# A change to a kernel

A Trainium2 kernel in raw Bass for eight cores. Each change is traced through the code before it is run; then its result is given, and at the end why.

## The inputs

From the reference program:

~~~python
D_MODEL = 1024
BATCH = 8
SEQ = 2048
DEPTH = 4
FOX_HEAD_DIM = 64
FOX_WIDTH = D_MODEL // 2
N_FOX_HEADS = FOX_WIDTH // FOX_HEAD_DIM
CONV_WIDTH = D_MODEL // 2
CONV_KERNEL = 3
N_MEM_HEADS = 4
MEM_HEAD_DIM = 128
MEM_WIDTH = N_MEM_HEADS * MEM_HEAD_DIM
MEM_TOKENS = 256
D_FF = -(-(8 * D_MODEL) // (3 * 256)) * 256
Q_BLOCK = 128
EPS = 1e-6
IN_SPLITS = (FOX_WIDTH, FOX_WIDTH, FOX_WIDTH, N_FOX_HEADS, CONV_WIDTH, CONV_WIDTH, CONV_WIDTH, D_MODEL, D_MODEL)
IN_WIDTH = sum(IN_SPLITS)
kernel_name = "fox_shortconv_gated_hybrid"
def setup_inputs(seed: int = 0) -> dict:
    key = jax.random.key(seed)
    ks = jax.random.split(key, 24)
    L, D = DEPTH, D_MODEL
    def w(k, shape, fan_in):
        return jax.random.normal(k, shape, jnp.float32) * (fan_in ** -0.5)
    def gain(k, shape):
        return 1.0 + 0.05 * jax.random.normal(k, shape, jnp.float32)
    return {
        "x": jax.random.normal(ks[0], (BATCH, SEQ, D), jnp.float32),
        "mem": jax.random.normal(ks[1], (BATCH, MEM_TOKENS, D), jnp.float32),
        "norm_mix": gain(ks[2], (L, D)),
        "w_in": w(ks[3], (L, D, IN_WIDTH), D),
        "b_f": 2.0 + 0.5 * jax.random.normal(ks[4], (L, N_FOX_HEADS), jnp.float32),
        "q_gain": gain(ks[5], (L, FOX_HEAD_DIM)),
        "k_gain": gain(ks[6], (L, FOX_HEAD_DIM)),
        "conv_w": w(ks[7], (L, CONV_KERNEL, CONV_WIDTH), CONV_KERNEL),
        "w_up_a": w(ks[8], (L, FOX_WIDTH, D), FOX_WIDTH),
        "w_up_b": w(ks[9], (L, CONV_WIDTH, D), CONV_WIDTH),
        "w_o": w(ks[10], (L, D, D), 2 * D),
        "norm_mem_q": gain(ks[11], (L, D)),
        "norm_mem_kv": gain(ks[12], (L, D)),
        "w_cq": w(ks[13], (L, D, MEM_WIDTH), D),
        "w_ckv": w(ks[14], (L, D, 2 * MEM_WIDTH), D),
        "cq_gain": gain(ks[15], (L, MEM_HEAD_DIM)),
        "ck_gain": gain(ks[16], (L, MEM_HEAD_DIM)),
        "w_co": w(ks[17], (L, MEM_WIDTH, D), MEM_WIDTH),
        "norm_ffn": gain(ks[18], (L, D)),
        "w_gu": w(ks[19], (L, D, 2 * D_FF), D),
        "w_down": w(ks[20], (L, D_FF, D), D_FF),
    }
~~~

## The kernel

This version passes the check below. Parts that the changes do not touch are left out, as marked.

~~~python
import numpy as np
# ... lines 2 to 8 stand in the diff
F32 = mybir.dt.float32
BF16 = mybir.dt.bfloat16
AF = mybir.ActivationFunctionType
ALU = mybir.AluOpType
D = 1024
T = 2048
DEPTH = 4
# ... lines 16 to 23 left out
PV_N = 196
# ... lines 25 to 36 left out
        for pr in range(4):
# ... lines 38 to 40 left out
def _host_pvec(inp):
    pv = np.zeros((128, PV_N), np.float32)
# ... lines 43 to 60 left out
def _host_panels(inp):
    w_in, ck = _rows(inp["w_in"], 8), _rows(inp["w_ckv"], 8)
# ... lines 63 to 66 left out
    out = {
        "qkv": [cols(w_in, [i * 512 + p * 128 for i in range(3)], 128) for p in range(4)],
        "conv": [cols(w_in, [1544 + i * 512 + c * 128 for i in range(3)], 128) for c in range(4)],
        "gate": [np.concatenate([cols(w_in, [3080 + m * 128, 4104 + m * 128], 128), cols(uab, [m * 128, D + m * 128], 128)],
# ... lines 71 to 73 left out
        "ck": [cols(ck, [n * 256], 256) for n in range(2)],
        "cv": [cols(ck, [512 + n * 256], 256) for n in range(2)],
        "co": [cols(co, [n * 512], 512) for n in range(2)],
        "gu": [cols(gu, [c * 128, DFF + c * 128], 128) for c in range(22)],
# ... lines 78 to 84 stand in the diff
        self.nc, self.es = nc, es
        self.sems, self.n, self.count_at = {}, {}, {}
    def mark(self, name, *key, by=1):
        if name not in self.sems:
            self.sems[name] = self.es.enter_context(self.nc.semaphore("s_" + name))
        self.n[name] = self.n.get(name, 0) + by
        self.count_at[(name,) + key] = self.n[name]
        return self.sems[name], by
    def restart(self):
        self.n = {}
class Inst:
    def then_inc(self, sem, by):
        return self
# ... lines 98 to 102 left out
class Queue:
    def __init__(self, e, points):
        self.e, self.points, self.counting, self.come = e, points, isinstance(e, Counting), {}
    def wait_ge(self, name, *key):
        if self.counting:
            return
        v = self.points.count_at[(name,) + key]
        if self.come.get(name, 0) < v:
            self.e.wait_ge(self.points.sems[name], v)
            self.come[name] = v
    def free(self, place):
        for point in place[1]:
            self.wait_ge(*point)
        return place[0]
# ... lines 117 to 132 stand in the diff
    l: int
    a: tuple
    r: dict
class Weights:
    def __init__(self, add, order):
        self.add, self.order, self.next = add, order, 0
        self.busy, self.free_at = [False] * NW, [None] * NW
        self.cursor, self.at, self.used = 0, {}, []
    def pump(self):
        while self.next < len(self.order):
# ... lines 143 to 147 left out
            before = []
# ... lines 149 to 156 left out
    def need(self, l, what, *a):
        key = (l, what) + a
        if key not in self.used:
            self.used.append(key)
        if not self.order:
            return 0
        assert key in self.at, ("no place for a panel before its use", key, self.busy, self.order[self.next])
        return self.at[key]
# ... lines 165 to 171 stand in the diff
def plan(order=()):
    out = []
    bank_free = {}
    def add(kind, l, a, **res):
        out.append(Unit(kind, l, a, res))
    W = Weights(add, order)
# ... lines 178 to 228 stand in the diff
        for m in range(8):
            proj(l, 0, m, tb, W.need(l, "wo", m // 2, tb // 2), b6)
            if tb % 2 == 1 and m % 2 == 1:
                W.release(("pe_out", l, 0, m, tb), l, "wo", m // 2, tb // 2)
    def co(l, tb, m0, m1):
        for m in range(m0, m1):
            proj(l, 1, m, tb, W.need(l, "co", m // 4, tb // 2), b6)
            if tb % 2 == 1 and m % 4 == 3:
                W.release(("pe_out", l, 1, m, tb), l, "co", m // 4, tb // 2)
    def down(l, part, tbs, again):
        for mp in range(4):
            w = W.need(l, "down", part * 4 + mp, again)
            for m in (2 * mp, 2 * mp + 1):
                for tb in tbs:
                    proj(l, 2 + part, m, tb, w, b8)
            W.release(("pe_out", l, 2 + part, m, tb), l, "down", part * 4 + mp, again)
            yield
    def ffn(l, c, tb, again, last):
        add("ffn", l, (c, tb), w=W.need(l, "gu", c, again), Bg=b8.take(("act_silu", l, c, tb)),
            Bu=b8.take(("dve_act", l, c, tb)), t=tmp.take(("dve_act", l, c, tb)))
        if last:
# ... lines 250 to 268 stand in the diff
    def cqs(l, half):
        for n in range(half * 8, half * 8 + 9):
            if n < half * 8 + 8:
                h = n % 4
                add("mq1", l, (n,), w=W.need(l, "cq", h // 2, half), B=b6.take(("dve_mq", l, n)), q=sq.take(("pe_mqst", l, n)))
                if n % 8 == 5 or n % 8 == 7:
                    W.release(("pe_mq", l, n), l, "cq", h // 2, half)
# ... lines 276 to 281 left out
    def steps(l, half, others):
# ... lines 283 to 288 left out
        for _ in others:
            pass
    def run(pieces, n=1):
        for _ in range(n):
            next(pieces, None)
    W.pump()
    for tb in range(4):
# ... lines 296 to 378 stand in the diff
                for tb in (2 * half, 2 * half + 1):
                    add("gate", l, (m, tb), w=w, Bga=b6.take(("act_ga", l, m, tb)), Bua=b6.take(("dve_ma", l, m, tb)),
                        Bgb=b6.take(("act_gb", l, m, tb)), Bub=b6.take(("dve_mb", l, m, tb)),
                        ta=tmp.take(("dve_merge", l, m, tb)), tb=tmp.take(("dve_merge", l, m, tb)))
                    if tb % 2 == 1:
                        W.release(("pe_ub", l, m, tb), l, "gate", m, half)
                    yield
        kv = memkv(l)
        for n, _ in enumerate(gates_of(0)):
            if n >= 2:
                run(kv)
        for _ in kv:
# ... lines 391 to 443 left out
        for _ in e:
# ... lines 445 to 451 left out
        for _ in down(l, 0, (0, 1, 2, 3), 0):
# ... lines 453 to 456 left out
        for _ in down(l, 1, (0, 1), 0):
# ... lines 458 to 466 left out
        for _ in d:
# ... lines 468 to 470 left out
    if not order:
        return plan(tuple(W.used))
    return out
def build():
    nc = bass.Bass("TRN2", target_bir_lowering=False)
    x_d = nc.dram_tensor("x", [4, 128, 8, 512], F32, kind="ExternalInput").ap()
# ... lines 477 to 483 stand in the diff
    with ExitStack() as es:
        def sb(name, shape, dt):
            return es.enter_context(nc.sbuf_tensor(name, shape, dt))
        hT = sb("hT", [128, 8, T], F32)
        uT = sb("uT", [128, 8, T], BF16)
        KV = sb("KV", [128, 24576], BF16)
        WS = sb("WS", [128, NW * 1024], BF16)
        tmp = sb("tmp", [128, 4, 512], F32)
        PT = sb("PT", [128, 4, 2, 512], BF16)
        PS = sb("PS", [128, 2, 2, 512], BF16)
        sq = sb("sq", [128, 2, 512], BF16)
# ... lines 495 to 506 stand in the diff
        K = [KV[:, s * 2048:(s + 1) * 2048] for s in range(2)]
        V = [KV[:, 4096 + s * 2048:4096 + (s + 1) * 2048].rearrange("p (i c) -> p i c", c=128) for s in range(2)]
        MERGED = KV[:, 0:8192].rearrange("p (c t) -> p c t", c=8)
        QA = KV[:, 8192:16384].rearrange("p (c t) -> p c t", c=4)
        COUT = KV[:, 16384:24576].rearrange("p (c t) -> p c t", c=4)
        ACTT = KV[:, 0:22528].rearrange("p (c t) -> p c t", c=11)
        XBf = XB[:, :, :].rearrange("p a b -> p (a b)").bitcast(BF16)
        KMT = XBf[:, 0:1024].rearrange("p (h t) -> p h t", h=4)
# ... lines 515 to 520 stand in the diff
            return slice(tb * 512, (tb + 1) * 512)
        def panel(w, cols, off, kc, n):
            return WS[:, w * 1024:w * 1024 + cols].rearrange("p (k n) -> p k n", k=kc)[:, :, off:off + n]
        pts = Points(nc, es)
        mark = pts.mark
        units = plan()
        loads, qbank = {}, {}
        LAST = (3, 3, 7)
        def tensor_program(pe):
            def proj(b, wv, rhs, nk, u_of, *done):
# ... lines 531 to 534 left out
                i.then_inc(*mark(*done))
            def loaded(w):
                pe.wait_ge(f"dma_w{w}", *loads[w])
            for u in units:
# ... lines 539 to 541 left out
                elif k == "norm_b":
                    w, tb = a
                    b = pe.free(r["B"])
                    for n in range(4):
                        pe.wait_ge("dve_nsum", l, w, tb, n // 2)
                        i = pe.e.matmul(ps[:, b, :], lhsT=ONESD, rhs=PT[:, normp[(l, w, tb)][n // 2 * 2], n % 2, :], start=n == 0,
                                        stop=n == 3)
                    i.then_inc(*mark("pe_nst", l, w, tb))
# ... lines 550 to 559 stand in the diff
                    b = pe.free(r["B"])
                    loaded(r["w"])
                    proj(b, panel(r["w"], 3072, which * 128, 8, 128), lambda c: uT[:, c, tbs(tb)], 8, (l, 0, tb), "pe_qk", l, *a)
                elif k == "qk_b":
                    b = pe.free(r["B"])
                    pe.wait_ge("act_qsq", l, *a)
                    pe.e.matmul(ps[:, b, :], lhsT=BD64, rhs=sq[:, qsq[(l,) + a], :], start=True,
                                stop=True).then_inc(*mark("pe_qst", l, *a))
                elif k == "v":
# ... lines 569 to 578 left out
                    i.then_inc(*mark("pe_v", l, pr, g))
                elif k == "score":
                    pr, j, ii = a
                    for w in (0, 1):
                        pe.wait_ge("dve_qk", l, pr, j, w)
# ... lines 584 to 587 left out
                    for n in range(2):
                        i = 2 * ii + n
                        c0 = 128 * max(i - 4 * j, 0)
                        b = pe.free(r["B"][n])
                        for hh in range(2):
                            h = slice(64 * hh, 64 * hh + 64)
                            pe.e.matmul(ps[:, b + hh, c0:512], lhsT=K[pr % 2][h, i * 128:(i + 1) * 128],
                                        rhs=QA[h, pr, j * 512 + c0:(j + 1) * 512], start=True, stop=False)
                    for n in range(2):
                        c0 = 128 * max(2 * ii + n - 4 * j, 0)
                        for hh in range(2):
                            g = slice(64 * n + 32 * hh, 64 * n + 32 * hh + 32)
                            i = pe.e.matmul(ps[:, r["B"][n][0] + hh, c0:512], lhsT=L[g, pr, ii, :],
                                            rhs=R[g, j * 512 + c0:(j + 1) * 512], start=False, stop=True, tile_position=(64 * n + 32 * hh, 0))
# ... lines 602 to 613 stand in the diff
                        c0 = 128 * max(i - 4 * j, 0)
                        pe.wait_ge("dve_v", l, pr, i // 4)
                        if diag:
                            pe.wait_ge("pool_mask", l, *a, n)
                        else:
# ... lines 619 to 626 stand in the diff
                    elif diag:
                        c0 = 128 * (2 * ii - 4 * j)
                        parts = [(PT[:, p[0], :, :], c0, c0 + 128), (PS[:, s, :, :], c0 + 128, 512)]
                    if s is not None:
                        pe.wait_ge("dve_ps", l, *a)
# ... lines 632 to 640 stand in the diff
                    loaded(r["w"])
                    proj(b, panel(r["w"], 3072, (256, 0, 128)[n], 8, 128), lambda kk: uT[:, kk, tbs(tb)], 8, (l, 0, tb),
                         "pe_conv", l, *a)
                elif k == "gate":
# ... lines 645 to 647 left out
                    for bank, c0, k0, nk, src, done in (("Bga", 0, 0, 8, uT, "pe_ga"), ("Bua", 0, 8, 4, QA, "pe_ua"),
                                                        ("Bgb", 128, 0, 8, uT, "pe_gb"), ("Bub", 128, 8, 4, COUT, "pe_ub")):
                        b = pe.free(r[bank])
                        if src is QA:
                            pe.wait_ge("dve_fin", l, 3, tb)
                        elif src is COUT:
                            pe.wait_ge("dve_cout", l, 3, tb)
                        proj(b, wv[:, k0:k0 + nk, c0:c0 + 128], lambda kk: src[:, kk, tbs(tb)], nk, None, done, l, m, tb)
                elif k == "out":
# ... lines 657 to 659 left out
                    if o == 0:
                        pe.wait_ge("dve_merge", l, 7, tb)
                        wv, src, sl = panel(r["w"], 2048, m % 2 * 128, 8, 128), MERGED, tbs(tb % 2)
                    elif o == 1:
                        pe.wait_ge("dve_mo", l, tb * 4 + 3)
                        wv, src, sl = panel(r["w"], 2048, m % 4 * 128, 4, 128), COUT, tbs(tb)
                    else:
                        pe.wait_ge("dve_act", l, PARTS[o - 2][0] + 10, tb)
                        wv, src, sl = panel(r["w"], 2816, m % 2 * 128, 11, 128), ACTT, tbs(tb)
# ... lines 669 to 684 left out
                elif k == "memk_b":
# ... lines 686 to 688 left out
                    pe.e.matmul(ps[:, b, 0:256], lhsT=ONES128, rhs=sq[:, qsq[(l, h)], 0:256], start=True,
                                stop=True).then_inc(*mark("pe_mkst", l, h))
                elif k == "memv":
                    vh, i = a
# ... lines 693 to 698 left out
                    m.then_inc(*mark("pe_mv", l, vh, i))
# ... lines 700 to 711 left out
                elif k == "mq3":
# ... lines 713 to 716 left out
                    pe.wait_ge("dve_mk", l, h)
# ... lines 718 to 721 left out
                elif k == "mq4":
# ... lines 723 to 727 left out
                    pe.wait_ge("act_mv", l, 1, 1)
# ... lines 729 to 733 left out
                    pe.e.matmul(ps[:, b, :], lhsT=ONE1, rhs=PS[:, s, 0, :], start=True, stop=True).then_inc(*mark("pe_mo", l, n))
# ... lines 735 to 740 left out
        def scalar_program(act):
            def fn(out, in_, func, *done, **kw):
                act.e.activation(out=out, in_=in_, func=func, **kw).then_inc(*mark(*done))
# ... lines 744 to 748 left out
            for u in units:
# ... lines 750 to 767 left out
                elif k == "f":
                    tb, = a
                    t = tmp[0:8, act.free(r["t"]), :]
                    act.wait_ge("pe_f", l, tb)
                    fn(t, ps[0:8, r["B"][0], :], AF.Exp, "act_fe", l, tb, bias=pv2[0:8, 8 + l:9 + l], scale=-1.0)
                    act.wait_ge("act_fe", l, tb)
                    fn(t, t, AF.Ln, "act_fl", l, tb, bias=pv2[0:8, 13:14], scale=1.0)
# ... lines 775 to 783 stand in the diff
                    rsqrt(tmp[:, t, :], r["B"][0], 512, "act_qrs", l, *a)
# ... lines 785 to 801 stand in the diff
                elif k == "conv" and a[2] == 0:
                    c, tb, _ = a
                    g = act.free(r["g"])
                    act.wait_ge("pe_conv", l, *a)
                    fn(tmp[:, g, :], ps[:, r["B"][0], :], AF.Copy, "act_cc", l, c, tb)
# ... lines 807 to 825 left out
                elif k == "memk_b":
                    h, = a
                    t = act.free(r["t"])
                    act.wait_ge("pe_mkst", l, h)
                    rsqrt(tmp[:, t, 0:256], r["B"][0], 256, "act_mk", l, h)
                elif k == "memv":
                    vh, i = a
                    act.wait_ge("dve_cout", l, 3, 3)
                    act.wait_ge("pe_mv", l, vh, i)
# ... lines 835 to 866 left out
        def vector_program(dve):
# ... lines 868 to 877 left out
            for u in units:
                k, l, a, r = u.kind, u.l, u.a, u.r
                if k == "norm_a":
                    w, tb = a
                    p = [q[0] for q in r["p"]]
                    for n in range(2):
                        dve.wait_ge("act_nsq", l, w, tb, 2 * n + 1)
                        dve.e.tensor_tensor(out=PT[:, p[2 * n], :, :], in0=PT[:, p[2 * n], :, :], in1=PT[:, p[2 * n + 1], :, :],
                                            op=ALU.add).then_inc(*mark("dve_nsum", l, w, tb, n))
# ... lines 887 to 900 left out
                elif k == "f":
                    tb, = a
                    t, c = tmp[0:8, r["t"][0], :], tmp[0:8, dve.free(r["c"]), :]
# ... lines 904 to 906 left out
                    dve.e.tensor_tensor_scan(out=c, data0=t, data1=t, initial=0.0 if tb == 0 else sm[0:8, tb - 1:tb],
                                             op0=ALU.add, op1=ALU.max).then_inc(*mark("dve_scan", l, tb))
                    dve.wait_ge("dve_scan", l, tb)
# ... lines 910 to 919 stand in the diff
                        if n < 2:
# ... lines 921 to 926 stand in the diff
                        dve.wait_ge("pe_out", l - 1, 3, 7, 3)
                    if which == 1 and pr > 1:
# ... lines 929 to 935 stand in the diff
                    pr, g = a
                    if l:
                        dve.wait_ge("pe_out", l - 1, 3, 7, 3)
                    if pr > 1:
                        dve.wait_ge("pe_pv", l, pr - 2, 3, 7)
# ... lines 941 to 947 stand in the diff
                    c0 = 128 * (2 * ii + 1 - 4 * j) if diag else 0
                    dve.wait_ge("pool_mask" if diag else "act_exp", l, *a, 1)
                    dve.e.tensor_tensor(out=PS[:, s, :, c0:512], in0=PT[:, p[0], :, c0:512], in1=PT[:, p[1], :, c0:512],
                                        op=ALU.add).then_inc(*mark("dve_ps", l, *a))
                elif k == "fin":
                    pr, j = a
                    dve.wait_ge("act_fin", l, *a)
                    dve.e.tensor_tensor(out=QA[:, pr, tbs(j)], in0=ps[:, 4, :], in1=tmp[:, r["t"][0], :],
                                        op=ALU.mult).then_inc(*mark("dve_fin", l, *a))
                elif k == "conv":
                    c, tb, n = a
                    w0, w1, w2 = (pcol(PV_CONV + (l * 3 + i) * 4 + c) for i in range(3))
                    if n == 1:
                        x, before = r["x"]
# ... lines 962 to 966 left out
                        else:
                            dve.wait_ge("dve_cz", l, c, tb - 1)
                            dve.e.tensor_copy(out=XB[:, x, 0:2], in_=XB[:, before, 512:514]).then_inc(*mark("dve_xb0", l, c, tb))
                        dve.wait_ge("act_cc", l, c, tb)
                        dve.wait_ge("pe_conv", l, *a)
                        dve.e.tensor_tensor(out=XB[:, x, 2:514], in0=ps[:, r["B"][0], :], in1=tmp[:, r["g"][0], :],
                                            op=ALU.mult).then_inc(*mark("dve_cz", l, c, tb))
                        y = tmp[:, dve.free(r["y"]), :]
                        dve.wait_ge("dve_xb0", l, c, tb)
                        dve.wait_ge("dve_cz", l, c, tb)
# ... lines 977 to 979 left out
                        dve.e.scalar_tensor_tensor(out=y, in0=XB[:, x, 1:513], scalar=w1, in1=y, op0=ALU.mult,
                                                   op1=ALU.add).then_inc(*mark("dve_y", l, c, tb, 1))
                        dve.wait_ge("dve_y", l, c, tb, 1)
                        dve.e.scalar_tensor_tensor(out=y, in0=XB[:, x, 2:514], scalar=w2, in1=y, op0=ALU.mult,
                                                   op1=ALU.add).then_inc(*mark("dve_y", l, c, tb, 2))
                    elif n == 2:
                        dve.wait_ge("dve_y", l, c, tb, 2)
                        dve.wait_ge("pe_conv", l, *a)
                        dve.e.tensor_tensor(out=COUT[:, c, tbs(tb)], in0=ps[:, r["B"][0], :], in1=tmp[:, r["y"][0], :],
                                            op=ALU.mult).then_inc(*mark("dve_cout", l, c, tb))
                elif k == "gate":
# ... lines 991 to 998 left out
                    if tb < 2:
                        dve.wait_ge("pe_pv", l, *LAST)
# ... lines 1001 to 1004 left out
                    dve.e.tensor_tensor(out=MERGED[:, m, tbs(tb % 2)], in0=ta, in1=tb_,
                                        op=ALU.add).then_inc(*mark("dve_merge", l, m, tb))
                elif k == "out":
# ... lines 1008 to 1011 left out
                    dve.e.tensor_tensor(out=hT[:, m, tbs(tb)], in0=ps[:, r["B"][0], :], in1=hT[:, m, tbs(tb)],
                                        op=ALU.add).then_inc(*mark("dve_res", l, o, m, tb))
# ... lines 1014 to 1022 left out
                elif k == "memk_b":
                    h, = a
                    dve.wait_ge("act_mk", l, h)
                    dve.e.scalar_tensor_tensor(out=KMT[:, h, :], in0=ps[:, qbank[(l, h)], 0:256], scalar=pcol(PV_CKG + l),
                                               in1=tmp[:, r["t"][0], 0:256], op0=ALU.mult, op1=ALU.mult).then_inc(*mark("dve_mk", l, h))
                elif k == "mq2":
# ... lines 1029 to 1032 left out
                    dve.e.scalar_tensor_tensor(out=QA[:, h, tbs(tb)], in0=ps[:, qbank[(l, "m", n)], :], scalar=pv2[:, 4 + l:5 + l],
                                               in1=tmp[:, r["t"][0], :], op0=ALU.mult, op1=ALU.mult).then_inc(*mark("dve_mq", l, n))
                elif k == "mq3":
# ... lines 1036 to 1038 left out
                    dve.e.tensor_tensor(out=PS[:, s, 0, :], in0=PT[:, p, 0, :], in1=PT[:, p, 1, :],
                                        op=ALU.add).then_inc(*mark("dve_mps", l, n))
# ... lines 1041 to 1044 left out
                    dve.e.tensor_tensor(out=COUT[:, h, tbs(tb)], in0=ps[:, r["Bo"][0], :], in1=tmp[:, r["t"][0], :],
                                        op=ALU.mult).then_inc(*mark("dve_mo", l, n))
                elif k == "ffn":
# ... lines 1048 to 1054 left out
                    if 8 <= c < 11:
                        dve.wait_ge("pe_out", l, 1, 7, 3)
                    if c >= 11:
                        dve.wait_ge("pe_out", l, 2, 7, tb)
# ... lines 1059 to 1078 stand in the diff
                            c0 = 128 * (2 * ii + n - 4 * j)
                            pm = PT[:, ptile[(l,) + a][n], :, c0:c0 + 128]
                            pool.wait_ge("act_exp", l, *a, n)
                            pool.e.affine_select(out=pm, in_=pm, pattern=[[0, 2], [1, 128]], compare_op=ALU.is_ge, fill=0.0,
                                                 base=0, channel_multiplier=-1).then_inc(*mark("pool_mask", l, *a, n))
        def sync_program(sp):
            for dst, src in ((cbf, cbf_d), (pv, pv_d)):
                sp.e.dma_start(out=dst[:, :], in_=src[:, :]).then_inc(*mark("sp_const", by=16))
            for u in units:
# ... lines 1088 to 1100 stand in the diff
                    sp.wait_ge("dve_L")
                    sp.wait_ge("dve_R")
                    for g in range(4):
                        rows = ct_d[l].rearrange("h t n -> (h t) n")
                        sp.e.dma_start(out=R[32 * g:32 * g + 24, tbs(tb)], in_=rows[:, tbs(tb)]).then_inc(*mark(f"sp_lr{tb}", l, by=16))
                        for pr in range(4):
                            keys = ct_d[l, 2 * pr + g % 2, :, tbs(tb)].rearrange("t (i two s) -> t i two s", two=2, s=128)
# ... lines 1108 to 1114 stand in the diff
                    o, m, tb = a
# ... lines 1116 to 1122 stand in the diff
        pts.restart()
        block = es.enter_context(nc.Block())
        block.sync(lambda e: sync_program(Queue(e, pts)))
# ... lines 1126 to 1149 left out
~~~

## The check

Each version is built for the chip and then run in the instruction-level simulator with its race detector on. The run must end, and the outputs must be finite and agree with the reference within bounds. A version can fail by a data race, a semaphore race, a deadlock, NaN or inf, wrong values, a read of memory that it has not written, or a refusal by the build. The simulator fills memory that was never written with NaN and refuses most reads of bytes that still belong to an earlier tile. The race detector takes semaphore waits and drains, with what follows from them, as order. Queue order serves between TensorE's matmuls and transposes, except in the row-tile case below; on another engine it does not order a compute instruction's write after an earlier compute instruction's read, whatever the distance. It also counts as data races, when nothing orders them, two engines on one PSUM bank and 32-partition quadrant, reads included; two matmuls from different row tiles of one tiling mode into one bank and quadrant; and two Pool instructions in which different Q7 cores both read or both write the same 16 partitions, the cores being counted from each operand's start partition. A wait on an engine's compute instruction covers its earlier compute instructions. Most reads of SBUF or PSUM bytes last written under another tensor's name are refused, padding included.

## Change 1, to the kernel above

~~~diff
--- before.py
+++ after.py
@@ -2,7 +2,6 @@
 import ml_dtypes
 from contextlib import ExitStack
 from dataclasses import dataclass
-from itertools import islice
 import concourse.bass as bass
 import concourse.mybir as mybir
 from concourse.bass_utils import run_bass_kernel_spmd
@@ -78,7 +77,7 @@
         "down": [cols(dn[:, :, c0:c0 + n, :], [mp * 256], 256) for c0, n in PARTS for mp in range(4)],
     }
     out = {k: np.ascontiguousarray(np.stack(v, axis=1), dtype=np.float32) for k, v in out.items()}
-    out["wf"] = np.ascontiguousarray(w_in[..., 1536:1544].reshape(DEPTH, 128, 64), dtype=np.float32)
+    out["wf"] = np.ascontiguousarray(w_in[..., 1536:1544].transpose(1, 0, 2, 3).reshape(128, DEPTH * 64), dtype=np.float32)
     return out
 class Points:
     def __init__(self, nc, es):
@@ -117,16 +116,15 @@
 class Ring:
     def __init__(self, places, freed=None):
         self.places, self.i, self.freed = places, 0, {} if freed is None else freed
-    def take(self, free_at):
+    def take(self, *free_at):
         p = self.places[self.i % len(self.places)]
         self.i += 1
         parts = p if isinstance(p, tuple) else (p,)
         before = []
         for q in parts:
-            if q in self.freed and self.freed[q] not in before:
-                before.append(self.freed[q])
+            before += [point for point in self.freed.get(q, ()) if point not in before]
             self.freed[q] = free_at
-        return (parts[0] if isinstance(p, tuple) else p), before
+        return parts[0], before
 @dataclass
 class Unit:
     kind: str
@@ -165,7 +163,7 @@
     def release(self, point, l, what, *a):
         if not self.order:
             return
-        s = self.at[(l, what) + a]
+        s = self.at.pop((l, what) + a)
         for q in range(s, s + PANELS[what][2]):
             self.busy[q], self.free_at[q] = False, point
         self.pump()
@@ -178,51 +176,64 @@
     b8 = Ring(list(range(8)), bank_free)
     b6 = Ring(list(range(6)), bank_free)
     mpair = Ring([(6, 7)], bank_free)
+    mkv = Ring([6, 7], bank_free)
     spair = Ring([(0, 1), (2, 3)], bank_free)
-    qx, yx = Ring([6], bank_free), Ring([7], bank_free)
-    proj_x, proj_y = [b8], [b8]
+    xy = Ring([6, 7], bank_free)
+    pj = [b8]
     obank, dbank = Ring([4], bank_free), Ring([5], bank_free)
-    tmp, sq, pt, psum, xb = Ring([0, 1, 2, 3]), Ring([0, 1]), Ring([0, 1, 2, 3]), Ring([0, 1]), Ring([0, 1])
+    tiles = {}
+    tmp, tr, tg, ty = Ring([0, 1, 2, 3], tiles), Ring([0, 1], tiles), Ring([2], tiles), Ring([3], tiles)
+    sq, pt, psum, xb, raw = Ring([0, 1]), Ring([0, 1, 2, 3]), Ring([0, 1]), Ring([0, 1]), Ring([0, 1])
     def norm_a(l, w, tb):
         add("norm_a", l, (w, tb), p=[pt.take(("pe_nst", l, w, tb)) for _ in range(4)])
     def norm_b(l, w, tb, banks):
         add("norm_b", l, (w, tb), B=banks.take(("act_rl", l, w, tb)), t=tmp.take(("dve_u", l, w, tb, 7)))
     def f(l, tb):
-        add("f", l, (tb,), B=proj_y[0].take(("act_fe", l, tb)), t=tmp.take(("dve_scan", l, tb)), c=tmp.take(("dve_ct", l, tb)))
+        add("f", l, (tb,), B=pj[0].take(("act_fe", l, tb)), t=tmp.take(("dve_scan", l, tb)), c=tmp.take(("dve_ct", l, tb)),
+            s=[psum.take((f"sp_ct{tb}", l)) for _ in range(2)])
+    uses = {}
+    def used_qkv(l, pr, point):
+        uses[(l, pr)] = uses.get((l, pr), 0) + 1
+        if uses[(l, pr)] == 12:
+            W.release(point, l, "qkv", pr)
     def qk_a(l, pr, tb, which):
-        add("qk_a", l, (pr, tb, which), w=W.need(l, "qkv", pr), B=proj_x[0].take(("dve_qk", l, pr, tb, which)),
-            q=sq.take(("pe_qst", l, pr, tb, which)))
-        if (tb, which) == (3, 1):
-            W.release(("pe_qk", l, pr, 3, 1), l, "qkv", pr)
+        add("qk_a", l, (pr, tb, which), w=W.need(l, "qkv", pr), B=pj[0].take(("dve_raw", l, pr, tb, which)),
+            q=sq.take(("pe_qst", l, pr, tb, which)), x=raw.take(("dve_qk", l, pr, tb, which)))
+        used_qkv(l, pr, ("pe_qk", l, pr, tb, which))
     def qk_b(l, pr, tb, which):
-        add("qk_b", l, (pr, tb, which), B=proj_y[0].take(("act_qrsl", l, pr, tb, which)),
-            t=tmp.take(("dve_qk", l, pr, tb, which)))
+        add("qk_b", l, (pr, tb, which), B=pj[0].take(("act_qrsl", l, pr, tb, which)),
+            t=tr.take(("dve_qk", l, pr, tb, which)))
     def v(l, pr, g):
-        add("v", l, (pr, g), w=W.need(l, "qkv", pr), B=proj_y[0].take(("dve_v", l, pr, g)))
+        add("v", l, (pr, g), w=W.need(l, "qkv", pr), B=pj[0].take(("dve_v", l, pr, g)))
+        used_qkv(l, pr, ("pe_v", l, pr, g))
     gs = {}
     def conv(l, c, tb, n):
         w = W.need(l, "conv", c)
         if n == 0:
-            gs[0] = tmp.take(("dve_cz", l, c, tb))
-            add("conv", l, (c, tb, n), w=w, B=proj_y[0].take(("act_cc", l, c, tb)), g=gs[0])
+            gs[0] = tg.take(("dve_cz", l, c, tb))
+            add("conv", l, (c, tb, n), w=w, B=pj[0].take(("act_cc", l, c, tb)), g=gs[0])
         elif n == 1:
-            gs[1], x = tmp.take(("dve_cout", l, c, tb)), xb.take(None)[0]
-            add("conv", l, (c, tb, n), w=w, B=proj_y[0].take(("dve_cz", l, c, tb)), g=gs[0], y=gs[1], x=(x, 1 - x))
+            gs[1], x = ty.take(("dve_cout", l, c, tb)), xb.take()[0]
+            add("conv", l, (c, tb, n), w=w, B=pj[0].take(("dve_cz", l, c, tb)), g=gs[0], y=gs[1], x=(x, 1 - x))
         else:
-            add("conv", l, (c, tb, n), w=w, B=proj_y[0].take(("dve_cout", l, c, tb)), y=gs[1])
+            add("conv", l, (c, tb, n), w=w, B=pj[0].take(("dve_cout", l, c, tb)), y=gs[1])
             if tb == 3:
                 W.release(("pe_conv", l, c, 3, 2), l, "conv", c)
     def score(l, pr, j, ii):
         add("score", l, (pr, j, ii), B=[spair.take(("act_exp", l, pr, j, ii, n)) for n in range(2)],
-            p=[pt.take(("pe_pv", l, pr, j, ii)) for _ in range(2)],
-            s=psum.take(("pe_pv", l, pr, j, ii)) if j or ii else None)
+            p=[pt.take(("pe_sum" if ii >= 2 * j else "pe_pv", l, pr, j, ii), *([("dve_ps", l, pr, j, ii)] if j or ii else []))
+               for _ in range(2)])
+    def exp1(l, pr, j, ii):
+        add("exp1", l, (pr, j, ii), s=psum.take(("pe_sum", l, pr, j, ii)) if j or ii else None)
     ob = {}
     def pv(l, pr, j, ii):
         if ii == 0:
             ob[0], ob[1] = obank.take(("dve_fin", l, pr, j)), dbank.take(("act_finl", l, pr, j))
-        add("pv", l, (pr, j, ii), Bo=ob[0], Bd=ob[1])
-        if ii == 2 * j + 1:
-            add("fin", l, (pr, j), t=tmp.take(("dve_fin", l, pr, j)))
+        add("pv", l, (pr, j, ii), B=ob[0])
+    def sums(l, pr, j, ii):
+        add("sum", l, (pr, j, ii), B=ob[1])
+    def fin(l, pr, j):
+        add("fin", l, (pr, j), t=tr.take(("dve_fin", l, pr, j)))
     def proj(l, o, m, tb, w, banks):
         add("out", l, (o, m, tb), w=w, B=banks.take(("dve_res", l, o, m, tb)))
     def wo(l, tb):
@@ -250,19 +261,19 @@
             W.release(("pe_ffn", l, c, tb), l, "gu", c, again)
     def memkv(l):
         if l == 0:
-            add("memr", l, (), B=b6.take(("act_memrl",)))
+            add("memr", l, (), B=mkv.take(("act_memrl",)))
         add("memn", l, (), p=[pt.take(("dve_memnt", l)) for _ in range(4)], s=[psum.take(("pe_mv", l, 1, 1)) for _ in range(2)])
         yield
         for h in range(4):
-            add("memk_a", l, (h,), w=W.need(l, "ck", h // 2), B=b6.take(("dve_mk", l, h)), q=sq.take(("pe_mkst", l, h)))
+            add("memk_a", l, (h,), w=W.need(l, "ck", h // 2), B=mkv.take(("dve_mk", l, h)), q=sq.take(("pe_mkst", l, h)))
             if h % 2:
                 W.release(("pe_mk", l, h), l, "ck", h // 2)
             yield
-            add("memk_b", l, (h,), B=b6.take(("act_mkl", l, h)), t=tmp.take(("dve_mk", l, h)))
+            add("memk_b", l, (h,), B=mkv.take(("act_mkl", l, h)), t=tmp.take(("dve_mk", l, h)))
             yield
         for vh in range(2):
             for i in range(2):
-                add("memv", l, (vh, i), w=W.need(l, "cv", vh), B=b6.take(("act_mv", l, vh, i)))
+                add("memv", l, (vh, i), w=W.need(l, "cv", vh), B=mkv.take(("act_mv", l, vh, i)))
                 if i:
                     W.release(("pe_mv", l, vh, i), l, "cv", vh)
                 yield
@@ -296,83 +307,80 @@
         add("xload", 0, (tb,))
     for l in range(DEPTH):
         add("first", l, ())
-        def qkv(pr, tb, between=()):
-            between = iter(between)
+        def qkv(pr, tb):
             for w in (0, 1):
-                yield 8, lambda w=w: qk_a(l, pr, tb, w)
-                yield from islice(between, 1)
-                yield 1, lambda w=w: qk_b(l, pr, tb, w)
-                if w == 0:
-                    yield 8, lambda: v(l, pr, tb)
-            yield from between
+                qk_a(l, pr, tb, w)
+            v(l, pr, tb)
+            for w in (0, 1):
+                qk_b(l, pr, tb, w)
         def convs(c, tb):
             for n in range(3):
-                yield 8, lambda n=n: conv(l, c, tb, n)
-        def do(pieces):
-            for _, piece in pieces:
-                piece()
+                conv(l, c, tb, n)
         if l == 0:
             norm_a(l, 0, 0)
             norm_b(l, 0, 0, b8)
             f(l, 0)
-            do(qkv(0, 0))
+            qkv(0, 0)
             norm_a(l, 0, 1)
-            do(convs(0, 0))
+            convs(0, 0)
             norm_b(l, 0, 1, b8)
             f(l, 1)
-            do(qkv(0, 1))
+            qkv(0, 1)
             norm_a(l, 0, 2)
-            do(convs(0, 1))
+            convs(0, 1)
             norm_b(l, 0, 2, b8)
             norm_a(l, 0, 3)
         else:
+            qkv(0, 0)
             f(l, 0)
-            f(l, 1)
-            do(qkv(0, 0))
             norm_b(l, 0, 2, b8)
             norm_a(l, 0, 3)
-            do(qkv(0, 1))
-            do(convs(0, 0))
-            do(convs(0, 1))
+            qkv(0, 1)
+            f(l, 1)
+            convs(0, 0)
+            convs(0, 1)
         norm_b(l, 0, 3, b8)
+        qkv(0, 2)
         f(l, 2)
-        do(qkv(0, 2))
+        qkv(0, 3)
         f(l, 3)
-        proj_x[0], proj_y[0] = qx, yx
-        todo = []
-        rest = [(c, tb) for c in range(4) for tb in range(4)][2:]
+        pj[0] = xy
+        rest = [(c, tb, n) for c in range(4) for tb in range(4) for n in range(3)][6:]
+        def pieces(pr):
+            for n in range(20):
+                tb, d = n // 5, n % 5
+                if pr == 3 or d > 2:
+                    if pr < 3 and d == 3:
+                        qk_b(l, pr + 1, tb, 1)
+                    if rest:
+                        conv(l, *rest.pop(0))
+                elif d == 1:
+                    qk_b(l, pr + 1, tb, 0)
+                    v(l, pr + 1, tb)
+                else:
+                    qk_a(l, pr + 1, tb, d // 2)
+                yield
+        late, unsummed = [], []
+        def values():
+            pr, j, ii = late.pop(0)
+            pv(l, pr, j, ii)
+            unsummed.append((pr, j, ii))
+            while len(unsummed) > (0 if ii >= 2 * j else 1):
+                sums(l, *unsummed.pop(0))
+            if ii == 2 * j + 1:
+                fin(l, pr, j)
         for pr in range(4):
-            other = []
-            for _ in range((2, 3, 3, 6)[pr]):
-                other += convs(*rest.pop(0))
-            work = list(qkv(0, 3, other[:1])) if pr == 0 else []
-            other = other[len(work) and 1:]
-            if pr < 3:
-                for tb in range(4):
-                    work += qkv(pr + 1, tb, other[:2])
-                    other = other[2:]
-            todo.append(work + other)
-        late = []
-        for pr in range(4):
-            work = todo[pr]
-            slots, done, n = sum(s for s, _ in work), 0, 0
-            def some_work(upto):
-                nonlocal done
-                while work and done < slots * upto / 20:
-                    s, piece = work.pop(0)
-                    piece()
-                    done += s
+            ahead = pieces(pr)
             for j in range(4):
                 for ii in range(2 * j + 2):
+                    next(ahead)
                     score(l, pr, j, ii)
                     late.append((pr, j, ii))
-                    n += 1
-                    some_work(n - 0.5)
                     if len(late) > 1:
-                        pv(l, *late.pop(0))
-                    some_work(n)
-        proj_x[0], proj_y[0] = b8, b8
-        pv(l, *late.pop(0))
+                        values()
+                    exp1(l, pr, j, ii)
+        values()
+        pj[0] = b8
         def gates_of(half):
             for m in range(8):
                 w = W.need(l, "gate", m, half)
@@ -477,7 +485,7 @@
     mem_d = nc.dram_tensor("mem", [128, 8 * MEMT], F32, kind="ExternalInput").ap()
     cbf_d = nc.dram_tensor("cbf", [128, 516], BF16, kind="ExternalInput").ap()
     pv_d = nc.dram_tensor("pvec", [128, PV_N], F32, kind="ExternalInput").ap()
-    wf_d = nc.dram_tensor("wf", [DEPTH, 128, 64], F32, kind="ExternalInput").ap()
+    wf_d = nc.dram_tensor("wf", [128, DEPTH * 64], F32, kind="ExternalInput").ap()
     W = {n: nc.dram_tensor(n, [DEPTH, k, 128, c], F32, kind="ExternalInput").ap() for n, (k, c, _) in PANELS.items()}
     out_d = nc.dram_tensor("out", [8, 4, 128, 512], F32, kind="ExternalOutput").ap()
     ct_d = nc.dram_tensor("ct", [DEPTH, 8, 3, T], BF16).ap()
@@ -495,12 +503,12 @@
         L = sb("L", [128, 4, 8, 128], BF16)
         R = sb("R", [128, T], BF16)
         XB = sb("XB", [128, 2, 514], F32)
-        ct3 = sb("ct3", [128, 3, 512], BF16)
+        raw = sb("raw", [128, 2, 512], F32)
         rmem = sb("rmem", [128, MEMT], F32)
         cbf = sb("cbf_s", [128, 516], BF16)
         pv = sb("pv_s", [128, PV_N], F32)
         pv2 = sb("pv2_s", [128, 16], F32)
-        wf = sb("wf_s", [128, 8, 8], BF16)
+        wf = sb("wf_s", [128, DEPTH, 8, 8], BF16)
         sm = sb("small", [128, 4], F32)
         ps = es.enter_context(nc.psum_tensor("ps", [128, 8, 512], F32))
         BD64, ONES128, ONESD, ONE1 = (cbf[:, 128 * i:128 * i + 128] for i in range(4))
@@ -515,6 +523,7 @@
         VM = XBf[:, 1024:2048].rearrange("p (i c) -> p i c", i=2)
         MRAW = PT[:, :, :, :].rearrange("p a b c -> p (a b c)").bitcast(F32).rearrange("p (k t) -> p k t", k=8)
         MEMNT = PS[:, :, :, :].rearrange("p a b c -> p (a b c)").rearrange("p (k t) -> p k t", k=8)
+        ct3 = PS[:, :, :, :].rearrange("p a b c -> p (a b) c")
         def pcol(c):
             return pv[:, c:c + 1]
         def tbs(tb):
@@ -550,10 +559,10 @@
                 elif k == "f":
                     tb, = a
                     b = pe.free(r["B"])
-                    pe.wait_ge("dma_wf", l)
+                    pe.wait_ge("dma_wf")
                     for c in range(8):
                         pe.wait_ge("dve_u", l, 0, tb, c)
-                        i = pe.e.matmul(ps[0:8, b, :], lhsT=wf[:, c, :], rhs=uT[:, c, tbs(tb)], start=c == 0, stop=c == 7)
+                        i = pe.e.matmul(ps[0:8, b, :], lhsT=wf[:, l, c, :], rhs=uT[:, c, tbs(tb)], start=c == 0, stop=c == 7)
                     i.then_inc(*mark("pe_f", l, tb))
                 elif k == "qk_a":
                     pr, tb, which = a
@@ -602,12 +611,11 @@
                         i.then_inc(*mark("pe_s", l, *a, n))
                 elif k == "pv":
                     pr, j, ii = a
-                    bo, bd = r["Bo"][0], r["Bd"][0]
+                    b = r["B"][0]
                     if ii == 0:
-                        pe.free(r["Bo"])
-                        pe.free(r["Bd"])
+                        pe.free(r["B"])
                     diag = ii >= 2 * j
-                    p, s = ptile[(l,) + a], pstile[(l,) + a]
+                    p = ptile[(l,) + a]
                     end = ii == 2 * j + 1
                     for n in range(2):
                         i = 2 * ii + n
@@ -619,8 +627,17 @@
                             pe.wait_ge("act_exp", l, *a, n)
                         for hh in range(2):
                             h = slice(64 * hh, 64 * hh + 64)
-                            pe.e.matmul(ps[h, bo, c0:512], lhsT=V[pr % 2][:, i, h], rhs=PT[:, p[n], hh, c0:512], start=i == 0,
-                                        stop=end and n == 1)
+                            m = pe.e.matmul(ps[h, b, c0:512], lhsT=V[pr % 2][:, i, h], rhs=PT[:, p[n], hh, c0:512], start=i == 0,
+                                            stop=end and n == 1)
+                    m.then_inc(*mark("pe_pv", l, *a))
+                elif k == "sum":
+                    pr, j, ii = a
+                    b = r["B"][0]
+                    if ii == 0:
+                        pe.free(r["B"])
+                    diag = ii >= 2 * j
+                    p, s = ptile[(l,) + a], pstile[(l,) + a]
+                    end = ii == 2 * j + 1
                     parts = [(PS[:, s, :, :], 0, 512)]
                     if s is None:
                         parts = [(PT[:, p[0], :, :], 0, 512), (PT[:, p[1], :, :], 128, 512)]
@@ -632,9 +649,9 @@
                     for n, (src, c0, c1) in enumerate(parts):
                         for hh in range(2):
                             h = slice(64 * hh, 64 * hh + 64)
-                            i = pe.e.matmul(ps[h, bd, c0:c1], lhsT=ONE1[:, 0:64], rhs=src[:, hh, c0:c1], start=ii == 0 and n == 0,
+                            i = pe.e.matmul(ps[h, b, c0:c1], lhsT=ONE1[:, 0:64], rhs=src[:, hh, c0:c1], start=ii == 0 and n == 0,
                                             stop=end and n == len(parts) - 1)
-                    i.then_inc(*mark("pe_pv", l, *a))
+                    i.then_inc(*mark("pe_sum", l, *a))
                 elif k == "conv":
                     c, tb, n = a
                     b = pe.free(r["B"])
@@ -775,9 +792,8 @@
                 elif k == "qk_a":
                     q = act.free(r["q"])
                     qsq[(l,) + a] = q
-                    qbank[(l,) + a] = r["B"][0]
-                    act.wait_ge("pe_qk", l, *a)
-                    fn(sq[:, q, :], ps[:, r["B"][0], :], AF.Square, "act_qsq", l, *a)
+                    act.wait_ge("dve_raw", l, *a)
+                    fn(sq[:, q, :], raw[:, r["x"][0], :], AF.Square, "act_qsq", l, *a)
                 elif k == "qk_b":
                     t = act.free(r["t"])
                     act.wait_ge("pe_qst", l, *a)
@@ -785,17 +801,23 @@
                 elif k == "score":
                     pr, j, ii = a
                     ptile[(l,) + a] = [p[0] for p in r["p"]]
+                    sbank[(l,) + a] = r["B"][1][0]
+                    p, b = act.free(r["p"][0]), r["B"][0][0]
+                    act.free(r["p"][1])
+                    c0 = 128 * max(2 * ii - 4 * j, 0)
+                    act.wait_ge("pe_s", l, *a, 0)
+                    fn(PT[:, p, :, c0:512], ps[:, b:b + 2, c0:512], AF.Exp, "act_exp", l, *a, 0)
+                elif k == "exp1":
+                    pr, j, ii = a
                     pstile[(l,) + a] = None if r["s"] is None else r["s"][0]
-                    for n in range(2):
-                        p = act.free(r["p"][n])
-                        b = r["B"][n][0]
-                        c0 = 128 * max(2 * ii + n - 4 * j, 0)
-                        act.wait_ge("pe_s", l, *a, n)
-                        fn(PT[:, p, :, c0:512], ps[:, b:b + 2, c0:512], AF.Exp, "act_exp", l, *a, n)
+                    p, b = ptile[(l,) + a][1], sbank[(l,) + a]
+                    c0 = 128 * max(2 * ii + 1 - 4 * j, 0)
+                    act.wait_ge("pe_s", l, *a, 1)
+                    fn(PT[:, p, :, c0:512], ps[:, b:b + 2, c0:512], AF.Exp, "act_exp", l, *a, 1)
                 elif k == "fin":
                     pr, j = a
                     t = act.free(r["t"])
-                    act.wait_ge("pe_pv", l, pr, j, 2 * j + 1)
+                    act.wait_ge("pe_sum", l, pr, j, 2 * j + 1)
                     fn(tmp[:, t, :], ps[:, 5, :], AF.Ln, "act_finl", l, *a)
                     act.wait_ge("act_finl", l, *a)
                     fn(tmp[:, t, :], tmp[:, t, :], AF.Exp, "act_fin", l, *a, scale=-1.0)
@@ -910,10 +932,8 @@
                     if tb < 3:
                         dve.e.tensor_copy(out=sm[0:8, tb:tb + 1], in_=c[:, 511:512]).then_inc(*mark("dve_carry", l, tb))
                         dve.wait_ge("dve_carry", l, tb)
-                    if tb:
-                        dve.wait_ge(f"sp_ct{tb - 1}", l)
-                    elif l:
-                        dve.wait_ge("sp_ct3", l - 1)
+                    for s in r["s"]:
+                        dve.free(s)
                     for n in range(3):
                         dve.e.tensor_copy(out=ct3[0:8, n, :], in_=c).then_inc(
                             *(mark("dve_ct", l, tb) if n == 2 else mark("dve_ctn", l, tb, n)))
@@ -921,6 +941,10 @@
                             dve.wait_ge("dve_ctn", l, tb, n)
                             dve.e.tensor_tensor(out=c, in0=c, in1=ct3[0:8, n, :], op=ALU.subtract).then_inc(*mark("dve_cf", l, tb, n))
                             dve.wait_ge("dve_cf", l, tb, n)
+                elif k == "qk_a":
+                    rtile[(l,) + a] = dve.free(r["x"])
+                    dve.wait_ge("pe_qk", l, *a)
+                    dve.e.tensor_copy(out=raw[:, r["x"][0], :], in_=ps[:, r["B"][0], :]).then_inc(*mark("dve_raw", l, *a))
                 elif k == "qk_b":
                     pr, tb, which = a
                     if l:
@@ -929,7 +953,8 @@
                         dve.wait_ge("pe_s", l, pr - 2, 3, 7, 1)
                     dst = QA[:, pr, tbs(tb)] if which == 0 else K[pr % 2][:, tbs(tb)]
                     dve.wait_ge("act_qrs", l, *a)
-                    dve.e.scalar_tensor_tensor(out=dst, in0=ps[:, qbank[(l,) + a], :],
+                    dve.wait_ge("dve_raw", l, *a)
+                    dve.e.scalar_tensor_tensor(out=dst, in0=raw[:, rtile[(l,) + a], :],
                                                scalar=pv2[:, l:l + 1] if which == 0 else pcol(PV_KG + l),
                                                in1=tmp[:, r["t"][0], :], op0=ALU.mult, op1=ALU.mult).then_inc(*mark("dve_qk", l, *a))
                 elif k == "v":
@@ -941,7 +966,7 @@
                     dve.wait_ge("pe_v", l, pr, g)
                     dve.e.tensor_copy(out=V[pr % 2][:, 4 * g:4 * g + 4, :],
                                       in_=ps[:, r["B"][0], :].rearrange("p (a b) -> p a b", b=128)).then_inc(*mark("dve_v", l, pr, g))
-                elif k == "score" and r["s"] is not None:
+                elif k == "exp1" and r["s"] is not None:
                     pr, j, ii = a
                     p, s = ptile[(l,) + a], dve.free(r["s"])
                     diag = ii >= 2 * j
@@ -1059,20 +1084,18 @@
                     dve.e.tensor_tensor(out=ACTT[:, c % 11, tbs(tb)], in0=ps[:, r["Bu"][0], :], in1=tmp[:, r["t"][0], :],
                                         op=ALU.mult).then_inc(*mark("dve_act", l, c, tb))
         def gpsimd_program(pool):
+            pool.e.dma_start(out=wf[:, :, :, :].rearrange("p l k n -> p (l k n)"), in_=wf_d[:, :]).then_inc(*mark("dma_wf", by=16))
+            pool.wait_ge("sp_x02")
             for u in units:
                 k, l, a, r = u.kind, u.l, u.a, u.r
-                if k == "first":
-                    if l:
-                        pool.wait_ge("pe_f", l - 1, 3)
-                    pool.e.dma_start(out=wf[:, :, :].rearrange("p k n -> p (k n)"), in_=wf_d[l]).then_inc(*mark("dma_wf", l, by=16))
-                elif k == "load":
+                if k == "load":
                     w, before = r["w"]
                     for point in before:
                         pool.wait_ge(*point)
                     cols = PANELS[a[0]][1]
                     pool.e.dma_start(out=WS[:, w * 1024:w * 1024 + cols], in_=W[a[0]][l, a[1]], max_dma_last_dim=2048
                                      ).then_inc(*mark(f"dma_w{w}", l, *a, by=16))
-                elif k == "score":
+                elif k == "exp1":
                     pr, j, ii = a
                     if ii >= 2 * j:
                         for n in range(2):
@@ -1088,13 +1111,15 @@
                 k, l, a, r = u.kind, u.l, u.a, u.r
                 if k == "xload":
                     tb, = a
+                    if tb in (1, 2):
+                        sp.wait_ge(f"dma_w{(0, 3)[tb - 1]}", 0, ("qkv", "conv")[tb - 1], 0)
                     for q in range(4):
                         sp.e.dma_start(out=hT[:, 2 * q:2 * q + 2, tbs(tb)], in_=x_d[tb, :, 2 * q:2 * q + 2, :]
                                        ).then_inc(*mark(f"sp_x{tb}{q}", by=16))
                 elif k == "f":
                     tb, = a
                     sp.wait_ge("dve_ct", l, tb)
-                    sp.e.dma_start(out=ct_d[l, :, :, tbs(tb)], in_=ct3[0:8, :, :]).then_inc(*mark(f"sp_ct{tb}", l, by=16))
+                    sp.e.dma_start(out=ct_d[l, :, :, tbs(tb)], in_=ct3[0:8, 0:3, :]).then_inc(*mark(f"sp_ct{tb}", l, by=16))
                     sp.wait_ge(f"sp_ct{tb}", l)
                     if l:
                         sp.wait_ge("pe_s", l - 1, *LAST, 1)
@@ -1108,7 +1133,7 @@
                             sp.e.dma_start(out=L[32 * g + 24:32 * g + 27, pr, 2 * tb:2 * tb + 2, :], in_=keys[:, :, g // 2, :]
                                            ).then_inc(*mark(f"sp_lr{tb}", l, by=16))
                 elif k == "memr" or (k == "memn" and l):
-                    sp.wait_ge("pe_pv", l, *LAST)
+                    sp.wait_ge("pe_sum", l, *LAST)
                     sp.e.dma_start(out=PT[:, :, :, :].rearrange("p a b c -> p (a b c)").bitcast(F32), in_=mem_d[:, :]
                                    ).then_inc(*mark("sp_mem", l, by=16))
                 elif k == "out" and l == DEPTH - 1 and a[0] == 3:
@@ -1116,7 +1141,7 @@
                     sp.wait_ge("dve_res", l, o, m, tb)
                     sp.e.dma_start(out=out_d[m, tb], in_=hT[:, m, tbs(tb)]).then_inc(*mark("sp_out", l, m, tb, by=16))
             sp.wait_ge("sp_out", DEPTH - 1, 7, 3)
-        qsq, ptile, pstile, mtile, normp = {}, {}, {}, {}, {}
+        qsq, ptile, pstile, mtile, normp, sbank, rtile = {}, {}, {}, {}, {}, {}, {}
         programs = (sync_program, scalar_program, gpsimd_program, vector_program, tensor_program)
         for program in programs:
             program(Queue(Counting(), pts))
~~~

### Trace

1. Hunks in order.
- `islice` import goes.
- Host `wf` becomes `[128, DEPTH*64]`.
- `Ring.take` accepts several free points.
- `release` pops the panel's place.
- New rings: `mkv` and `xy` on banks 6, 7; `tr`/`tg`/`ty` share dict `tiles` with `tmp`; `raw` has two slots.
- `f` takes both `psum` slots. `qk_a` copies to `raw`. `score` splits off `exp1`; `pv` splits off `sum` and `fin`.
- `memkv` moves to `mkv`; the attention schedule is rewritten.
- Buffers: `ct3` becomes a view of `PS`, `raw` is new, `wf` is loaded once.
- Engine programs follow, with semaphores `dve_raw`, `pe_sum`, `dma_wf` and waits between `xload` and the Pool loads.

2. `wf`: the old reshape to `(DEPTH,128,64)` means the slice is `(DEPTH,128,8,8)`. The transpose gives `(128,DEPTH,8,8)`, matching `wf[:, l, c, :]` and the DMA view `p (l k n)`. The F32 to BF16 cast is issued from Pool, where the Trainium skill's DMA page puts casting. PE reads it after `pe.wait_ge("dma_wf")`, key `()` on both sides.

3. Space, in bytes per partition: hT 65536, uT 32768, KV 49152, tmp 8192, PT 8192, PS 4096, sq 2048, L 8192, R 4096, XB 4112, raw 4096, rmem 1024, cbf 1032, pv 784, pv2 64, wf 512, small 16. The sum is 193912, and about 208 KiB, or about 212,800, is usable, which leaves about 18,900 for WS at 2048 per slot. Nine slots give 212344, or about 72 more if each tensor is padded to 32 bytes; both fit. Ten slots would not fit now. `NW` is not printed. Nine or fewer is by far the more natural value, so a small doubt stays.

4. `take`: a plain place gives `parts=(p,)`, so `parts[0]` is p; a tuple gives its first bank, as before. `xb.take()` stores `()`. `tiles` starts empty but is not None, so all four rings share it. `before` collects every point of the last owner.

5. Is any place asked for while its holder's freeing unit is still in the future? `g` (slot 2) is taken at conv n=0 and freed by `dve_cz` at n=1; `y` (slot 3) is taken at n=1 and freed by `dve_cout` at n=2. Of the units between these pieces only `qk_b` and `fin` take `tmp` slots, 0 and 1. `raw` is taken by `qk_a` and freed by `dve_qk` in `qk_b`. `qkv` runs a0, a1, v, b0, b1 with two slots, and `pieces` runs a, b+v, a, b. Every wait points backwards in unit order.

6. `raw` overwrite: the next `tensor_copy` waits `dve_qk` of the slot's last user. That instruction waited `act_qrs`, which waited `pe_qst`, which waited `act_qsq`. So ACT's Square read is ordered too. The `qk_a` bank is now read by DVE alone, and its free point `dve_raw` covers that read. The final product takes `raw`, `tmp` and a `[P,1]` scalar, all fp32 in SBUF from partition 0.

7. Score loop, item n in unit order: pieces, `score(n)`, `pv(n-1)`, sums, `exp1(n)`. ACT's exp0(n) overwrites the PT tile of n-2. For a non-diagonal n-2 the readers are `pv` and `dve_ps`, and both are in the take. For a diagonal one, `sum` reads `PT[p[0]]` as well; the point is `pe_sum`, which follows `pv` on PE, plus `dve_ps`. For j=0, ii=0 there is no PS, and `pe_sum` covers both tiles. ACT waits for both tiles at `score`, so the later `exp1` write is covered.

8. Does the one-item lag of `sum` cycle with two PS slots? `exp1(n)` on DVE waits `pe_sum(n-2)`. In a non-diagonal run, `sums(n-2)` is emitted in `values()` for n-1, which comes after `score(n)` but before `exp1(n)`. `score(n)` on PE needs `act_exp(n-1,0)` and `act_exp(n-1,1)`, both in earlier units. At ii=2j the `while` drains to zero, so all sums of j are out before `fin` and before the next `ob[1]` is taken. First trip: `values` for (0,0,0) runs after `score(0,0,1)`, and its sum uses `s is None`. Last: the `values()` after the loop handles (3,3,7) and drains. No cycle.

9. `fin`: ACT waits `pe_sum` at ii=2j+1, later in PE's queue than the last `pv`. DVE reads bank 4 after `act_fin`, so bank 4 is complete and the QA readers are done. Banks 4 and 5 reopen on `dve_fin` and `act_finl`.

10. V reuse: DVE `v(2,0)` waits `pe_pv(0,3,7)`. That `pv` is emitted by the first `values()` of pr=1, after `score(1,0,0)`. `v(2,0)` comes at piece n=1, the following trip, so it is later by one trip. `qk_b(2,0,0)` needs `pe_s(0,3,7,1)`, already issued. Pr=2 is alike.

11. Counts: the score loop has 2+4+6+8=20 trips, and `pieces` yields 20. There are 42 conv pieces left; 8 in each of pr 0 to 2 leaves 18 for pr 3's 20, guarded by `if rest`. `used_qkv` reaches 12 from eight `qk_a` and four `v`.

12. Panels: with nine slots, qkv0, conv0 and qkv1 sit at 0, 3 and 6. Conv1 can take 0, qkv2 3 once conv0 ends in pr 0, qkv3 6, conv2 0, conv3 3. Each is free before its need. Popping `at` is harmful only if a released panel is asked for again; printed `wo`, `co`, `gate` and `cq` release on their last use. The search in lines 143 to 156 is left out.

13. `ct3` over `PS`: rows 0 to 2 of `(a b)` touch both psum slots, and `f` takes both. DVE frees each before writing. The next owner waits `sp_ct{tb}`, which lands when the store has read the bytes. This replaces the removed `sp_ct` waits. Both names are one tensor, so no foreign-name read arises.

14. Startup: Pool waits `sp_x02`, from tb 0, which SP issues without a wait. SP at tb 1 and 2 waits `dma_w0` for qkv 0 and `dma_w3` for conv 0. The use order starts qkv0, conv0, at three slots for 3072 columns each. The keys match, and there is no cycle.

15. Dictionaries: `ptile`, `pstile` and `sbank` are set in the scalar program, before gpsimd, vector and tensor are traced; `rtile` is set and read in vector. Memory phase: SP waits `pe_sum` LAST, which waited `dve_ps` LAST, so every PT reader is done. `mkv` alternates 6 and 7 while gates use `b6`; `memk_a` holds one bank and `memk_b` takes the other.

16. No fault follows from the printed lines. The riskiest new access is `exp1`'s DVE write to `PS` while `sum` lags by one item; `s=psum.take(("pe_sum", ...))` with `dve.free(r["s"])` closes it. Remaining doubts are the unseen panel search, `NW`, and any hidden use of `islice`. The version is expected to pass.

Verdict before the run: it passes the check (chance of passing: 84 in 100).

### Result

The version passed the check. It also gave the right result on a Trainium2 chip.

## Why change 1 passed

A near version failed with a data race:

~~~text
PsumBankConflict: PSUM bank conflict (core 0): DVE READ(ps) and the earlier Activation READ(ps) both use PSUM bank 2, partitions 0-31, and nothing orders them: the earlier instruction is Activation instruction #9 and engine DVE is only synchronized with Activation instructions through #8.
Prior Instruction I-532 : ACT Activation out=[dt.bfloat16@sq_set:[[1024, 128], [1, 512]]] in=[dt.float32@ps_set+1024:[[4096, 128], [1, 512]], 0, 1, 0] func=ActivationFunctionType.Square  update:S[s_act_qsq]++1
Current Instruction I-8404 : DVE TensorCopy out=[dt.float32@raw_set:[[1024, 128], [1, 512]]] in=[dt.float32@ps_set+1024:[[4096, 128], [1, 512]]]  update:S[s_dve_raw]++1
~~~

From that version to this one:

~~~diff
--- before.py
+++ after.py
@@ -164,5 +164,5 @@
         if not self.order:
             return
-        s = self.at[(l, what) + a]
+        s = self.at.pop((l, what) + a)
         for q in range(s, s + PANELS[what][2]):
             self.busy[q], self.free_at[q] = False, point
@@ -192,9 +192,13 @@
         add("f", l, (tb,), B=pj[0].take(("act_fe", l, tb)), t=tmp.take(("dve_scan", l, tb)), c=tmp.take(("dve_ct", l, tb)),
             s=[psum.take((f"sp_ct{tb}", l)) for _ in range(2)])
+    uses = {}
+    def used_qkv(l, pr, point):
+        uses[(l, pr)] = uses.get((l, pr), 0) + 1
+        if uses[(l, pr)] == 12:
+            W.release(point, l, "qkv", pr)
     def qk_a(l, pr, tb, which):
-        add("qk_a", l, (pr, tb, which), w=W.need(l, "qkv", pr), B=pj[0].take(("act_qsq", l, pr, tb, which), ("dve_raw", l, pr, tb, which)),
+        add("qk_a", l, (pr, tb, which), w=W.need(l, "qkv", pr), B=pj[0].take(("dve_raw", l, pr, tb, which)),
             q=sq.take(("pe_qst", l, pr, tb, which)), x=raw.take(("dve_qk", l, pr, tb, which)))
-        if (tb, which) == (3, 1):
-            W.release(("pe_qk", l, pr, 3, 1), l, "qkv", pr)
+        used_qkv(l, pr, ("pe_qk", l, pr, tb, which))
     def qk_b(l, pr, tb, which):
         add("qk_b", l, (pr, tb, which), B=pj[0].take(("act_qrsl", l, pr, tb, which)),
@@ -202,4 +206,5 @@
     def v(l, pr, g):
         add("v", l, (pr, g), w=W.need(l, "qkv", pr), B=pj[0].take(("dve_v", l, pr, g)))
+        used_qkv(l, pr, ("pe_v", l, pr, g))
     gs = {}
     def conv(l, c, tb, n):
@@ -788,6 +793,6 @@
                     q = act.free(r["q"])
                     qsq[(l,) + a] = q
-                    act.wait_ge("pe_qk", l, *a)
-                    fn(sq[:, q, :], ps[:, r["B"][0], :], AF.Square, "act_qsq", l, *a)
+                    act.wait_ge("dve_raw", l, *a)
+                    fn(sq[:, q, :], raw[:, r["x"][0], :], AF.Square, "act_qsq", l, *a)
                 elif k == "qk_b":
                     t = act.free(r["t"])
~~~

The easiest place to break was the projection bank of `qk_a`. In the near version two engines read it: ACT squared `ps[:, r["B"][0], :]` after `pe_qk`, and DVE copied the same bank to `raw`. Neither waited for the other. The message names exactly that pair: ACT's Square out of `ps` into `sq` (Activation instruction #9), and DVE's TensorCopy into `raw`, both on bank 2, partitions 0-31, with DVE synchronized only through Activation #8. Taking both `act_qsq` and `dve_raw` as the bank's free points ordered only the next owner, not the two readers.

The rule comes from the check's text and the Trainium skill's PSUM page: two engines on one bank and quadrant collide, reads included.

In this version ACT waits on `act.wait_ge("dve_raw", l, *a)` and squares `raw[:, r["x"][0], :]`. DVE alone reads the bank, so `dve_raw` suffices as the free point. Both engines then read `raw` in SBUF, where two reads do not conflict. The `raw` slot is rewritten only after `dve_qk`, whose instruction waited `act_qrs`, behind `pe_qst` and `act_qsq`, so the Square has finished.

The `used_qkv` edits delay the panel's release to its twelfth use, covering `v`; the message does not concern them. The version also gave the right result on a chip.

The trace in hindsight. The forecast was right. Step 6 decided it: "The `qk_a` bank is now read by DVE alone", with the chain from `dve_qk` back to `act_qsq`. The near version's run supports exactly that.

Recounted: 193912 bytes; 18 conv pieces against pr 3's 20 slots; twelve uses per panel; 20 trips. One detail is false: step 10 says that `qk_b(2,0,0)` needs `pe_s(0,3,7,1)`, but that wait stands under `if which == 1 and pr > 1:`, so it belongs to `qk_b(2,0,1)`, two pieces later. The score is already issued there too, so the conclusion holds.

Steps 3 and 12 assumed nine slots, since `NW` is not printed, and the panel search is left out. The pass settles that the build fits and finds a place for each panel, and that no left-out line needs `islice`.

Step 16 named the `PS` write under the lagging `sum` as the riskiest access; the near version shows the `qk_a` bank was the nearer risk.

To carry over. When a change adds a second engine's read of a PSUM bank, check that one reader waits for the other or reads an SBUF copy instead; listing both as free points orders only the bank's next owner.
